# A change to a kernel

A Trainium2 kernel in raw Bass. Each change is traced through the code before it is run; then its result is given, and at the end why.

## The inputs

From the reference program:

~~~python
D_MODEL = 1024
BATCH = 1
SEQ = 2048
DEPTH = 1
DEC_BATCH = 1
DEC_SEQ = 32
PAST_LEN = 4096
CHUNK = 64
Q_BLOCK = 2 * CHUNK
HEAD_DIM = 64
D_R = D_MODEL // 2
D_F = D_MODEL - D_R
D_MIX = D_R + D_F
RWKV_HEADS = D_R // HEAD_DIM
FOX_HEADS = D_F // HEAD_DIM
DECAY_LORA = 64
A_LORA = 64
G_LORA = 128
RWKV_COLS = 3 * D_R + DECAY_LORA + A_LORA + G_LORA
FOX_COLS = 3 * D_F + FOX_HEADS + D_F
IN_COLS = RWKV_COLS + FOX_COLS
SHIFT = 2
N_EXPERTS = 32
N_GROUPS = 4
EXPERTS_PER_GROUP = N_EXPERTS // N_GROUPS
TOP_K = 2
D_EXPERT = D_MODEL // 2
MOE_BLOCK = 128
ALPHA = (2 * DEPTH) ** 0.25
BETA = (8 * DEPTH) ** -0.25
FORGET_BIAS = 3.0
LN_EPS = 1e-5
GN_EPS = 64e-5
QK_EPS = 1e-6
SCALE = HEAD_DIM ** -0.5
kernel_name = 'hybrid_rwkv7_fox_grouped_moe_stream_step'
~~~

The reference program's inputs, by name, type and shape:

~~~text
x_prompt: float32 [1, 2048, 1024]
x_sample: float32 [1, 32, 1024]
cache_fox_k: float32 [1, 1, 4096, 8, 64]
cache_fox_v: float32 [1, 1, 4096, 8, 64]
cache_fox_logf: float32 [1, 1, 4096, 8]
state_rwkv: float32 [1, 1, 8, 64, 64]
state_rwkv_shift: float32 [1, 1, 1, 1792]
w_in: float32 [1, 1024, 3848]
rwkv_mu: float32 [1, 1792]
rwkv_w0: float32 [1, 512]
rwkv_w2: float32 [1, 64, 512]
rwkv_a0: float32 [1, 512]
rwkv_a2: float32 [1, 64, 512]
rwkv_g2: float32 [1, 128, 512]
rwkv_k_k: float32 [1, 512]
rwkv_k_a: float32 [1, 512]
rwkv_r_k: float32 [1, 8, 64]
rwkv_lnx_w: float32 [1, 512]
rwkv_lnx_b: float32 [1, 512]
fox_b_f: float32 [1, 8]
fox_q_g: float32 [1, 64]
fox_k_g: float32 [1, 64]
w_out: float32 [1, 1024, 1024]
ln1_g: float32 [1, 1024]
ln1_b: float32 [1, 1024]
ln2_g: float32 [1, 1024]
ln2_b: float32 [1, 1024]
router_w: float32 [1024, 32]
router_b: float32 [32]
moe_w1: float32 [1, 32, 1024, 512]
moe_w3: float32 [1, 32, 1024, 512]
moe_w2: float32 [1, 32, 512, 1024]
~~~

## The kernel

This version passes the check below. Parts that the changes do not touch are left out, as marked.

~~~python
from contextlib import ExitStack
import concourse.bass as bass
from concourse import mybir
F32 = mybir.dt.float32
I32 = mybir.dt.int32
U32 = mybir.dt.uint32
ALU = mybir.AluOpType
ACT = mybir.ActivationFunctionType
AX_X = mybir.AxisListType.X
P = 128
D = 1024
KD = D // P
SEQ = 2048
NEW = 32
PAST = 4096
NT = SEQ // P
# ... lines 17 to 19 left out
DH = 64
DG = HEADS * DH
PAIRS = HEADS // 2
# ... lines 23 to 42 left out
    def __init__(self, sem, names, ahead=1):
        self.sem, self.names, self.ahead, self.at = sem, names, ahead, 0
        assert len(set(names)) == len(names)
    def begin(self, eng):
        eng.nop().then_inc(self.sem, self.ahead * len(self.names))
    def done(self, name):
        assert self.names[self.at % len(self.names)] == name, (self.names[self.at % len(self.names)], name)
        self.at += 1
        return self.sem, 1
    def after(self, name, t):
        return self.sem, (t + self.ahead) * len(self.names) + self.names.index(name) + 1
def hold(eng, sem):
    eng.sem_inc(sem, 1)
def begin_stores(eng, stored, per_tile=16):
# ... lines 57 to 64 left out
    keep = {}
    def sb(name, shape, dt=F32):
        keep[name] = ctx.enter_context(nc.sbuf_tensor(name, shape, dt))
        return keep[name]
    ready = ctx.enter_context(nc.semaphore("constants_ready"))
    keep["constants_ready"] = ready
    ident, ones, upto, before, after = (sb(n, [P, P]) for n in ("ident", "ones", "upto", "before", "after"))
    halves, causal = sb("halves", [P, P]), sb("causal", [P, P])
# ... lines 73 to 75 left out
    sb("logits", [P, TILES, EXPERTS])
# ... lines 77 to 79 left out
    sb("row", [P, TILES, 2], I32)
# ... lines 81 to 118 left out
def fox_projection(nc, io, keep):
    with ExitStack() as ctx:
        def sb(name, shape, dt=F32):
            return ctx.enter_context(nc.sbuf_tensor(name, shape, dt))
        def sem(name):
            return ctx.enter_context(nc.semaphore(name))
        psum = [ctx.enter_context(nc.psum_tensor(f"fp{b}", [P, 512], F32)) for b in range(8)]
        X, Q, K, V, G, S, T = psum[0:2], psum[2], psum[3], psum[4], psum[5], psum[6], psum[7]
# ... lines 127 to 142 left out
        negc = sb("f_negc", [P, HEADS])
        qT = sb("f_qT", [P, 2, DG])
        kT = sb("f_kT", [P, 2, DG])
        cT = sb("f_cT", [HEADS, 2, P])
# ... lines 147 to 161 left out
        block = ctx.enter_context(nc.Block())
# ... lines 163 to 206 left out
        def _(pool):
            pool.wait_ge(*xpe.after("xT1", NT - 2))
            pool.memset(x[:, 0, :], 0.0).then_inc(pool_ready, 1)
# ... lines 210 to 293 left out
        def _(eng):
# ... lines 295 to 300 left out
            def tile(t, slot, j):
# ... lines 302 to 329 left out
                eng.reciprocal(ss[:, 2, :], ss[:, 1, :]).then_inc(*dve.done("rs"))
                eng.wait_ge(*dve.after("rs", t))
                eng.wait_ge(*pe.after("qT", t - 1))
                for n, (name, out, g) in enumerate((("q", qn[:, :], qg), ("k", kn[:, slot, :], kg))):
                    heads = out.rearrange("p (h d) -> p h d", d=DH)
# ... lines 335 to 340 left out
                eng.wait_ge(*pe.after("cT", t))
                eng.tensor_copy(cT[:, slot, :], S[0:HEADS, 128:128 + P]).then_inc(*dve.done("cT"))
                eng.wait_ge(*pe.after("kT", t))
                eng.tensor_copy(kT[:, slot, :], T[:, :]).then_inc(*dve.done("kT"))
            with eng.Fori(0, NT // 2) as j:
                for slot in (0, 1):
                    tile(2 * j + slot, slot, j)
            eng.wait_ge(*dve.after("carry", NT - 1))
            eng.memset(carry[:, :], 0.0).then_inc(carry_zeroed, 1)
            eng.wait_ge(carry_zeroed, 3)
            tile(NT, 0, NT // 2)
# ... lines 352 to 362 stand in the diff
        g2 = sb("r_g2", [P, DG])
        mu = sb("r_mu", [P, RCH])
        par = sb("r_par", [P, 7, PAIRS])
        one_ka = sb("r_one_ka", [P, PAIRS])
        x = sb("r_x", [P, 2, D])
        xT = sb("r_xT", [P, KD, P])
        pr = sb("r_pr", [P, RCH, P + 1])
        last = sb("r_last", [P, RCH])
# ... lines 371 to 373 left out
        def quad(name):
# ... lines 375 to 406 left out
        cleared = sem("r_cleared")
# ... lines 408 to 439 left out
        def emptied(uses, engines, step, t):
            i = [u[0] for u in uses].index(step)
            found = []
            for b in uses[i][1]:
                before = [u for u in uses[:i] if b in u[1]]
                u = before[-1] if before else [u for u in uses if b in u[1]][-1]
                found.append(engines[u[2][0]].after(u[2][1], t if before else t - 1))
            return found
# ... lines 448 to 451 left out
        def eight(tile, at=0):
# ... lines 453 to 462 left out
        block = ctx.enter_context(nc.Block())
# ... lines 464 to 632 left out
            def turn(u, name, bank, src, made):
                eng.wait_ge(*made)
                pre_free(name, u)
                for p in range(PAIRS):
                    mm = eng.transpose(pre_bank(bank)[:, p * P:(p + 1) * P], src[:, p, :], ident)
                mm.then_inc(*pre.done(name))
# ... lines 639 to 991 left out
        def _(eng):
# ... lines 993 to 999 left out
            eng.tensor_tensor(eye[:, :], keep["ident"][:, 0:C], keep["ident"][:, C:P], ALU.add).then_inc(eye_made, 1)
            for c in (0, 1):
                h = half_of(c)
                eng.tensor_copy(earlier[h, 0, :], keep["before"][h, h])
                eng.tensor_copy(earlier[h, 1, :], keep["upto"][h, h])
                eng.tensor_copy(later[h, :], keep["after"][h, h])
# ... lines 1006 to 1056 left out
                put(pdve, "nmax", u, eng.tensor_scalar(nrm[:, :, :], nrm[:, :, :], 1e-12, None, ALU.max))
# ... lines 1058 to 1082 left out
            def values(u):
                shift(u, "v", pre.after("vT", u - 1))
# ... lines 1085 to 1094 left out
            def masked(u):
# ... lines 1096 to 1099 left out
                def row(m, n=C):
# ... lines 1101 to 1156 left out
            def rest(t, s, j, *names):
# ... lines 1158 to 1183 left out
            def tile(t, slot, j, first=False, following=True):
                u, s = t + 1, 1 - slot
                def before(*names):
# ... lines 1187 to 1223 left out
                if following:
                    received(u, s)
                    masked(u)
# ... lines 1227 to 1229 left out
                    eng.wait_ge(state_pe, 2)
                    eng.tensor_copy(st[:, :, :], PA[:, 1, 0:PAIRS * DH].rearrange("p (a v) -> p a v", a=PAIRS))\
                       .then_inc(state_dve, 1)
            run(eng, prepare, tile)
            rest(NT, 0, NT // 2, "yc", "ysq", "var", "rstd", "y1", "y2", "y3", "y4", "out")
# ... lines 1235 to 1453 stand in the diff
    HG = HEADS // 2
    with ExitStack() as ctx:
        def sb(name, shape, dt=F32):
            return ctx.enter_context(nc.sbuf_tensor(name, shape, dt))
        def sem(name):
            return ctx.enter_context(nc.semaphore(name))
        bank = [ctx.enter_context(nc.psum_tensor(f"sp{b}", [P, 512], F32)) for b in range(8)]
# ... lines 1461 to 1463 left out
        negc = sb("c_negc", [HEADS, NEW])
# ... lines 1465 to 1471 left out
        kT = sb("c_kT", [P, 2, DG])
        v = sb("c_v", [P, CT + 1, DG])
        logit = sb("c_logit", [P, 2, KEYS])
        nmax = sb("c_nmax", [P, 2])
        total = sb("c_total", [P, 2])
        inv = sb("c_inv", [P, 2])
        pn = sb("c_pn", [P, 2, 2, P])
        pT = sb("c_pT", [P, 2, 2, P])
# ... lines 1480 to 1482 left out
        v_loaded = sem("c_v_loaded")
        made = sem("c_made")
        ready = sem("c_ready")
# ... lines 1486 to 1490 left out
        turned = (bank[3], bank[7])
        final_pe = sem("c_final_pe")
        soft = sem("c_soft")
        exped = sem("c_exped")
# ... lines 1495 to 1499 left out
        block = ctx.enter_context(nc.Block())
# ... lines 1501 to 1503 left out
        def _(sp):
# ... lines 1505 to 1513 left out
            with sp.Fori(0, CT // 2) as j:
                for s in (0, 1):
                    row = sp.snap(j * (-2 * P) + (CT - 1 - s) * P)
# ... lines 1517 to 1536 left out
        def _(eng):
# ... lines 1538 to 1541 left out
            ident = keep["ident"][:, :]
# ... lines 1543 to 1555 left out
            def turn(n, s, turn_no):
                eng.wait_ge(k_loaded[s], 16 * (turn_no + 1))
                if not (isinstance(n, int) and n < 2):
                    eng.wait_ge(*tact.after("T", n - 2))
                for a in range(PAIRS):
                    mm = eng.transpose(turned[s][:, a * P:(a + 1) * P], kc[:, s, a * P:(a + 1) * P], ident)
                mm.then_inc(*tpe.done("T"))
# ... lines 1563 to 1594 left out
            eng.wait_ge(v_loaded, 16)
            def turn_p(n, s, w=P):
                if not (isinstance(n, int) and n < 2):
                    eng.wait_ge(*vact.after("T", n - 2))
# ... lines 1599 to 1601 left out
                mm.then_inc(*vtpe.done("T"))
            def values(n, s, stop, w=P):
                tile = CT - 1 - n if isinstance(n, int) else eng.snap(n * -1 + (CT - 1))
                eng.wait_ge(*vact.after("T", n))
# ... lines 1606 to 1613 left out
            with eng.Fori(0, CT // 2 - 1) as j:
                for s in (0, 1):
                    turn_p(2 * j + s + 1, 1 - s)
                    values(2 * j + s, s, False)
            turn_p(CT - 1, 1)
            values(CT - 2, 0, False)
            turn_p(CT, 0, NEW)
            values(CT - 1, 1, False)
# ... lines 1622 to 1627 stand in the diff
            def turned_keys(n, s):
                eng.wait_ge(*tpe.after("T", n))
                eng.wait_ge(*kpe.after("s", n - 2))
                eng.copy(kT[:, s, :], turned[s][:, :]).then_inc(*tact.done("T"))
            def keys(n, s):
                eng.wait_ge(*kpe.after("s", n))
                eng.copy(logit[:, :, bass.ds(n * P, P)], bank[4][:, 0:2 * P].rearrange("p (g t) -> p g t", g=2))\
# ... lines 1635 to 1644 left out
            eng.copy(logit[:, :, PAST:KEYS], bank[4][:, 0:2 * P].rearrange("p (g t) -> p g t", g=2)[:, :, 0:NEW])\
               .then_inc(exped, 1)
            for g in (0, 1):
                eng.wait_ge(soft, g + 1)
                eng.activation(logit[:, g, :], logit[:, g, :], ACT.Exp, bias=nmax[:, g:g + 1],
                               accum_out=total[:, g:g + 1]).then_inc(exped, 1)
            def values(n, s, w=P):
                eng.wait_ge(*vtpe.after("T", n))
                eng.wait_ge(*vpe.after("o", n - 2))
                eng.copy(pT[0:w, s, :, :], turned_p[s][0:w, 0:2 * P].rearrange("p (g t) -> p g t", g=2))\
                   .then_inc(*vact.done("T"))
# ... lines 1656 to 1660 left out
        def _(eng):
# ... lines 1662 to 1675 left out
            for h in range(HEADS):
                a, e = divmod(h, 2)
                rows, i = slice(e * DH, (e + 1) * DH), h % HG
# ... lines 1679 to 1686 left out
            def values(n, s, w=P):
                eng.wait_ge(*vtpe.after("T", n - 2))
                for g in (0, 1):
                    eng.tensor_scalar(pn[:, s, g, 0:w], logit[:, g, bass.ds(n * P, w)], inv[:, g:g + 1], None, ALU.mult)\
                       .then_inc(*vdve.done(f"p{g}"))
# ... lines 1692 to 1696 left out
            eng.tensor_copy(keep["fy"][0:NEW, NT, :], bank[5][0:NEW, :])
def normalise(eng, dve, held, act_after, z, stats, mv, std, t):
    for half in (0, 1):
# ... lines 1700 to 1710 left out
def mix(nc, io, keep):
    with ExitStack() as ctx:
        def sb(name, shape, dt=F32):
            return ctx.enter_context(nc.sbuf_tensor(name, shape, dt))
        def sem(name):
            return ctx.enter_context(nc.semaphore(name))
# ... lines 1717 to 1733 left out
        loaded = [sem(f"m_loaded{s}") for s in (0, 1)]
# ... lines 1735 to 1743 left out
        block = ctx.enter_context(nc.Block())
# ... lines 1745 to 1782 left out
        def _(eng):
            eng.memset(keep["fy"][NEW:2 * NEW, NT, :], 0.0).then_inc(rest_zeroed, 1)
            eng.memset(keep["fy"][DH:P, NT, :], 0.0).then_inc(rest_zeroed, 1)
            eng.wait_ge(rest_zeroed, 2)
            eng.wait_ge(*dve.after("z1", NT - 2))
            eng.memset(x[:, 0, :], 0.0).then_inc(rows_padded, 1)
# ... lines 1789 to 1854 left out
                eng.tensor_tensor(f[:, :].unsqueeze(1), keep["fy"][:, bass.ds(t, 1), :], og[:, slot, :].unsqueeze(1),
                                  ALU.mult).then_inc(*mdve.done("f"))
# ... lines 1857 to 1875 left out
        def sb(name, shape, dt=F32):
            return ctx.enter_context(nc.sbuf_tensor(name, shape, dt))
        def sem(name):
            return ctx.enter_context(nc.semaphore(name))
        before = [ctx.enter_context(nc.psum_tensor(f"t_before{s}", [P, 512], F32)) for s in (0, 1)]
        total = [ctx.enter_context(nc.psum_tensor(f"t_total{s}", [P, 512], F32)) for s in (0, 1)]
        rb = sb("t_rb", [P, EXPERTS])
        score, sel, selm, gm, both, rank, base = (sb("t_" + n, [P, TILES, EXPERTS]) for n in (
            "score", "sel", "selm", "gm", "both", "rank", "base"))
# ... lines 1885 to 1891 left out
        bias_loaded, scored, padded, ranked = sem("t_bias_loaded"), sem("t_scored"), sem("t_padded"), sem("t_ranked")
        steps = sem("t_steps")
# ... lines 1894 to 1896 left out
        block = ctx.enter_context(nc.Block())
        @block.sync
        def _(sp):
            with nc.allow_non_contiguous_dma(reason="one row for all partitions"):
                sp.dma_start(rb[:, :], io["router_b"].unsqueeze(0).broadcast_to([P, EXPERTS])).then_inc(bias_loaded, 16)
        @block.gpsimd
        def _(eng):
            eng.memset(gs[:, :, :], FAR).then_inc(padded, 1)
        @block.scalar
        def _(eng):
            eng.activation(score[:, :, :], keep["logits"][:, :, :], ACT.Sigmoid).then_inc(scored, 1)
        @block.tensor
        def _(eng):
            eng.wait_ge(picked, 1)
            cols = NT * EXPERTS
            for s, (rows, tiles) in enumerate(((P, slice(0, NT)), (NEW, slice(NT, TILES)))):
                n = (tiles.stop - tiles.start) * EXPERTS
                rhs = both[0:rows, tiles, :].rearrange("p t e -> p (t e)")
                eng.matmul(before[s][:, 0:n], keep["before"][0:rows, :], rhs, start=True, stop=True)
                eng.matmul(total[s][:, 0:n], keep["ones"][0:rows, :], rhs, start=True, stop=True).then_inc(ranked, 1)
# ... lines 1917 to 1979 left out
        def sb(name, shape, dt=F32):
            return ctx.enter_context(nc.sbuf_tensor(name, shape, dt))
        def sem(name):
            return ctx.enter_context(nc.semaphore(name))
# ... lines 1984 to 1986 left out
        end, first = sb("d_end", [P, EXPERTS]), sb("d_first", [P, EXPERTS])
# ... lines 1988 to 1995 left out
        count_i, count = sb("d_count_i", [P, P], I32), sb("d_count", [P, P])
# ... lines 1997 to 1999 left out
        numbered, steps, marked, placed = sem("d_numbered"), sem("d_steps"), sem("d_marked"), sem("d_placed")
        block = ctx.enter_context(nc.Block())
# ... lines 2002 to 2058 left out
        def _(eng):
            eng.wait_ge(marked, 1)
            for n in range(N2):
                rows = P if n < 2 * NT else NEW
                mm = eng.matmul(frames[:, 0:BLOCKS], in_row[0:rows, n, :], in_block[0:rows, n, :],
                                start=(n == 0), stop=(n == N2 - 1))
            mm.then_inc(placed, 1)
        @block.gpsimd
        def _(eng):
            eng.iota(count_i[:, :], pattern=[[1, P]], base=0, channel_multiplier=0).then_inc(numbered, 1)
            eng.wait_ge(numbered, 1)
            eng.iota(frame_i[:, :], pattern=[[P, TILES], [0, 2]], base=0, channel_multiplier=1).then_inc(numbered, 1)
def experts(nc, io, keep):
    with ExitStack() as ctx:
        def sb(name, shape, dt=F32):
            return ctx.enter_context(nc.sbuf_tensor(name, shape, dt))
        def sem(name):
            return ctx.enter_context(nc.semaphore(name))
# ... lines 2077 to 2109 left out
        block = ctx.enter_context(nc.Block())
# ... lines 2111 to 2307 left out
def combine(nc, io, keep):
    with ExitStack() as ctx:
        def sb(name, shape, dt=F32):
            return ctx.enter_context(nc.sbuf_tensor(name, shape, dt))
        def sem(name):
            return ctx.enter_context(nc.semaphore(name))
        SLOTS = 4
# ... lines 2315 to 2318 left out
        scaled = sb("z_scaled", [P, P])
        diag = sb("z_diag", [P, SLOTS, 2, P])
# ... lines 2321 to 2332 left out
        done = Steps(sem("z_done_steps"), ["gain", "out"])
        block = ctx.enter_context(nc.Block())
        HALF = D // 2
        def turn(t):
            return t % SLOTS, t // SLOTS
# ... lines 2338 to 2363 left out
        def _(eng):
            pool.begin(eng)
            def gather(t):
                s, _ = turn(t)
                rows = NEW if t == NT else P
# ... lines 2369 to 2429 left out
        def _(eng):
            dve.begin(eng)
            done.begin(eng)
            eng.tensor_scalar(scaled[:, :], keep["ident"][:, :], ALPHA, None, ALU.mult).then_inc(scaled_made, 1)
# ... lines 2434 to 2437 left out
            def finish(t):
                s, _ = turn(t)
                eng.wait_ge(*act.after("norm", t))
                put(done, "gain", t, eng.tensor_tensor(z[:, s, :], z[:, s, :], gain[:, :], ALU.mult))
                eng.tensor_tensor(z[:, s, 0:HALF], z[:, s, 0:HALF], offset[:, 0:HALF], ALU.add).then_inc(*done.done("out"))
            for t in range(TILES):
                s, _ = turn(t)
                eng.wait_ge(*pe.after("sum", t))
# ... lines 2446 to 2456 left out
            finish(NT)
def build(nc, io):
    with ExitStack() as ctx:
        keep = constants(nc, ctx)
        for name in ("w_rwkv", "w_out"):
            keep[name + "_loaded"] = ctx.enter_context(nc.semaphore(name + "_loaded"))
        with ExitStack() as inner:
            keep["w_rwkv"] = inner.enter_context(nc.sbuf_tensor("w_rwkv", [P, KD, RCOLS], F32))
# ... lines 2465 to 2473 stand in the diff
        dispatch(nc, io, keep)
        experts(nc, io, keep)
        combine(nc, io, keep)
_INS = ['x_prompt', 'x_sample', 'cache_fox_k', 'cache_fox_v', 'cache_fox_logf', 'state_rwkv', 'state_rwkv_shift',
        'w_in', 'rwkv_mu', 'rwkv_w0', 'rwkv_w2', 'rwkv_a0', 'rwkv_a2', 'rwkv_g2', 'rwkv_k_k', 'rwkv_k_a', 'rwkv_r_k',
        'rwkv_lnx_w', 'rwkv_lnx_b', 'fox_b_f', 'fox_q_g', 'fox_k_g', 'w_out', 'ln1_g', 'ln1_b', 'ln2_g', 'ln2_b',
        'router_w', 'router_b', 'moe_w1', 'moe_w3', 'moe_w2']
_OUTS = [('y_prompt', (1, SEQ, D), (1, SEQ, D)), ('y_sample', (1, NEW, D), (1, NEW, D)),
         ('p_k', (SEQ, DG), (1, 1, SEQ, HEADS, DH)), ('p_v', (SEQ, DG), (1, 1, SEQ, HEADS, DH)),
# ... lines 2483 to 2495 left out
    arrays, io = {}, {}
# ... lines 2497 to 2499 left out
        io[name] = nc.dram_tensor(f"in_{name}", a.shape, mybir.dt.from_np(a.dtype), kind="ExternalInput").ap()
    for name, shape, _ in _OUTS:
        io[name] = nc.dram_tensor(f"out_{name}", shape, F32, kind="ExternalOutput").ap()
    for name, shape, dt in _SCRATCH:
        io[name] = nc.dram_tensor(f"scratch_{name}", shape, dt, kind="Internal").ap()
# ... lines 2505 to 2507 left out
~~~

## The check

Each version is built for the chip and then run in the instruction-level simulator with its race detector on. The run must end, and the outputs must be finite and agree with the reference within bounds. A version can fail by a data race, a semaphore race, a deadlock, NaN or inf, wrong values, a read of memory that it has not written, or a refusal by the build. The simulator fills memory that was never written with NaN and refuses most reads of bytes that still belong to an earlier tile.

## Change 1, to the kernel above

~~~diff
--- before.py
+++ after.py
@@ -352,11 +352,13 @@
 C = 64
 LEVELS = 6
 def rwkv(nc, io, keep):
+    semaphores = []
     with ExitStack() as ctx:
         def sb(name, shape, dt=F32):
             return ctx.enter_context(nc.sbuf_tensor(name, shape, dt))
         def sem(name):
-            return ctx.enter_context(nc.semaphore(name))
+            semaphores.append(nc.alloc_semaphore(name=name))
+            return semaphores[-1]
         PA, PB, CA, CB = (ctx.enter_context(nc.psum_tensor(f"rp_{n}", [P, 2, 512], F32)) for n in ("pa", "pb", "ca", "cb"))
         w = keep["w_rwkv"]
         w2 = sb("r_w2", [P, DG])
@@ -1235,219 +1237,333 @@
             eng.wait_ge(state_pe, 3)
             eng.wait_ge(state_dma, 16)
             eng.tensor_copy(io_st[:, :, :], PA[0:DH, 0, :].rearrange("v (h k) -> v h k", h=HEADS)).then_inc(state_dve, 1)
+    nc.clear_and_free_semaphores(semaphores)
 def fox_prompt(nc, io, keep):
     with ExitStack() as ctx:
         def sb(name, shape, dt=F32):
             return ctx.enter_context(nc.sbuf_tensor(name, shape, dt))
         def sem(name):
             return ctx.enter_context(nc.semaphore(name))
-        logits = ctx.enter_context(nc.psum_tensor("a_logits", [P, SEQ], F32))
-        turned = [ctx.enter_context(nc.psum_tensor(f"a_turned{b}", [P, 512], F32)) for b in range(2)]
+        BANDS = NT // 2
+        LATE = 6 * P
+        HALF = SEQ // 2
+        V_PIECES = 4
+        slot_of_band = [0, 1] + [2 + b % 2 for b in range(2, BANDS)]
+        slot_base = [0, 6 * P, 20 * P, 74 * P]
+        slot_end = 136 * P
+        score = [[ctx.enter_context(nc.psum_tensor(f"a_score{c}{e}", [P, 512], F32)) for e in (0, 1)] for c in (0, 1)]
+        turned = [ctx.enter_context(nc.psum_tensor(f"a_turned{b}", [P, 512], F32)) for b in range(3)]
         oT = ctx.enter_context(nc.psum_tensor("a_oT", [P, 512], F32))
-        o = ctx.enter_context(nc.psum_tensor("a_o", [P, 512], F32))
-        q = sb("a_q", [DH + 1, 2, SEQ])
-        k = sb("a_k", [DH + 1, 2, SEQ])
-        v = sb("a_v", [P, 2, NT, DH])
-        halves_sb = sb("a_halves", [P, 2, P])
-        two_idents = sb("a_two_idents", [P, DH])
-        pr = sb("a_p", [P, 2, SEQ])
-        pT = sb("a_pT", [P, 2, SEQ])
-        nmax = sb("a_nmax", [P, 2])
-        total = sb("a_total", [P, 2])
-        inv = sb("a_inv", [P, 2])
+        q = sb("a_q", [P, 2, SEQ])
+        k = sb("a_k", [P, 2, SEQ])
+        v = sb("a_v", [P, NT, P])
+        negc = sb("a_negc", [P, 2, 2, SEQ])
+        diag = sb("a_diag", [P, 4, 2, P])
+        z = sb("a_z", [P, slot_end])
+        pT = sb("a_pT", [P, 4, 512])
+        low = sb("a_low", [P, 4, 2, 2, 5])
+        total = sb("a_total", [P, 4, 2, 4])
+        inv = sb("a_inv", [P, 2, 4])
+        sums = sb("a_sums", [P, 2, 4])
+        oT_sb = sb("a_oT_sb", [P, 2, 2 * P])
         fy = keep["fy"]
-        idents_stacked = sem("a_idents_stacked")
-        v_loaded = [sem(f"a_v_loaded{s}") for s in (0, 1)]
-        qk_loaded = [sem(f"a_qk_loaded{s}") for s in (0, 1)]
-        ones_set = sem("a_ones_set")
-        quads = [-(-(t + 1) // 4) for t in range(NT)]
-        all_quads = [(t, c) for t in range(NT) for c in range(quads[t])]
-        owner = {(t, c): 2 * c < quads[t] for t, c in all_quads}
-        half = SEQ // 2
-        first_col = [half * (t % 2) if (t + 1) * P <= half else 0 for t in range(NT)]
-        def tensor_steps():
-            done = set()
-            for t in range(NT + 1):
-                if t < NT and t not in done:
-                    yield "s", t, 0
-                if t > 0:
-                    for c in range(quads[t - 1]):
-                        yield "T", t - 1, c
-                        if c == 0 and t > 1:
-                            yield "f", t - 2, 0
-                        if c == quads[t - 1] - 1 and (t + 2) * P <= half:
-                            done.add(t + 1)
-                            yield "s", t + 1, 0
-                        if c > 0:
-                            yield "o", t - 1, c - 1
-                    yield "o", t - 1, quads[t - 1] - 1
-            yield "f", NT - 1, 0
-        pe_names = [{"s": f"s{t}", "T": f"T{t}_{c}", "o": f"o{t}", "f": f"f{t}"}[kind] for kind, t, c in tensor_steps()
-                    if kind != "o" or c == quads[t] - 1]
-        dve_names, act_names = [], []
-        for t in range(NT + 1):
-            if t < NT:
-                dve_names.append(f"max{t}")
-            if t > 1:
-                dve_names.append(f"f{t - 2}")
-            if t > 0:
-                for c in range(quads[t - 1]):
-                    (act_names if owner[t - 1, c] else dve_names).append(f"T{t - 1}_{c}")
-                dve_names += [f"inv{t - 1}", f"oT{t - 1}"]
-            if t < NT:
-                act_names.append(f"exp{t}")
-        dve_names.append(f"f{NT - 1}")
-        pe = Steps(sem("a_pe_steps"), pe_names, ahead=2)
-        act = Steps(sem("a_act_steps"), act_names)
-        dve = Steps(sem("a_dve_steps"), dve_names)
-        def logits_read(t, h):
-            if t == 0:
-                return act.after(f"exp{NT - 1}", h - 1)
-            return act.after(f"exp{t - 2 if (t + 1) * P <= half else t - 1}", h)
-        def emptied(n, h):
-            if n >= 2:
-                t, c = all_quads[n - 2]
-                return (act if owner[t, c] else dve).after(f"T{t}_{c}", h)
-            t, c = all_quads[n - 2]
-            return (act if owner[t, c] else dve).after(f"T{t}_{c}", h - 1)
+        early_loaded = [sem(f"a_early_loaded{s}") for s in (0, 1)]
+        late_loaded = [sem(f"a_late_loaded{s}") for s in (0, 1)]
+        v_loaded = [sem(f"a_v_loaded{p}") for p in range(V_PIECES)]
+        masked = sem("a_masked")
+        scored = sem("a_scored")
+        reduced = sem("a_reduced")
+        exped = sem("a_exped")
+        turned_done = sem("a_turned_done")
+        act_copied = sem("a_act_copied")
+        dve_copied = sem("a_dve_copied")
+        attended = sem("a_attended")
+        summed = sem("a_summed")
+        inverted = sem("a_inverted")
+        oT_read = sem("a_oT_read")
+        turned_back = sem("a_turned_back")
+        scaled = sem("a_scaled")
+        def chunks(t):
+            n = (t + 1) * P
+            return [(t, c, min(512, n - 512 * c)) for c in range(-(-n // 512))]
+        def schedule():
+            def score_groups(bands):
+                every = [x for b in bands for t in (2 * b, 2 * b + 1) for x in chunks(t)]
+                return [every[i:i + 2] for i in range(0, len(every), 2)]
+            ready = []
+            def scores(j, group):
+                yield "S", j, group
+                for t, c, m in group:
+                    if c == len(chunks(t)) - 1:
+                        ready.extend((h, t, e, j) for h in range(-(-(t + 1) * P // HALF)) for e in (0, 1))
+                        ready.sort()
+            def exps(n):
+                for h, t, e, j in ready[:n]:
+                    yield "E", j, t, e, h
+                del ready[:n]
+            lag, back = [], []
+            for group in score_groups((0, 1, 2)):
+                yield from scores(0, group)
+            yield from exps(len(ready))
+            for j in range(PAIRS):
+                for bands, following in (((0, 1, 2), (3,)), ((3,), (4,)), ((4,), (5,)), ((5,), (6,)), ((6,), (7,)),
+                                         ((7,), (0, 1, 2))):
+                    of = j + (bands[0] == 7)
+                    groups = score_groups(following) if of < PAIRS else []
+                    duos = [(b, i) for b in bands for i in range(0, 2 * b + 2, 2)]
+                    due = [g * (len(duos) - 2) // max(1, len(groups)) for g in range(len(groups))]
+                    for n, (b, i) in enumerate(duos):
+                        yield "T", j, b, i, "act"
+                        yield "T", j, b, i + 1, "dve"
+                        yield from exps(2)
+                        for g, at in enumerate(due):
+                            if at == n:
+                                yield from scores(of, groups[g])
+                        now, lag = lag, [(j, b, i), (j, b, i + 1)]
+                        yield from (("V", *x) for x in now)
+                        yield from back
+                        back = [("O", *x[:2]) for x in now if x[2] == 2 * x[1] + 1]
+                    yield from exps(len(ready))
+            yield from (("V", *x) for x in lag)
+            yield "O", PAIRS - 1, BANDS - 1
+        steps = list(schedule())
+        parts, read_at, last_read = [], {}, {}
+        chunk_no, unit_free, mask_no, mask_free = {}, [], {}, []
+        turn_no, slots, copy_of = {}, [], {}
+        exp_no, value_no, back_no = {}, {}, {}
+        for kind, j, *rest in steps:
+            if kind == "S":
+                for t, c, m in rest[0]:
+                    chunk_no[j, t, c] = len(chunk_no)
+                    last = c == len(chunks(t)) - 1
+                    pieces = ([("plain", 0, m - P * last)] if m > P * last else []) + ([("diag", m - P, P)] if last else [])
+                    for what, at, n in pieces:
+                        for e in (0, 1):
+                            parts.append((j, t, c, e, what))
+                            read_at[j, t, c, e, what] = len(parts)
+                    unit_free.append([read_at[j, t, c, e, pieces[-1][0]] for e in (0, 1)])
+                    if last:
+                        mask_no[j, t] = len(mask_no)
+                        mask_free.append(len(parts))
+                        last_read[j, t] = [len(parts) - 1, len(parts)]
+            elif kind == "E":
+                exp_no[(j, *rest)] = len(exp_no) + 1
+            elif kind == "T":
+                b, i, who = rest
+                turn_no[j, b, i] = len(slots)
+                mine = sum(s[1] == who for s in slots) + 1
+                slots.append((act_copied if who == "act" else dve_copied, who, mine))
+                copy_of[j, b, i] = (slots[-1][0], mine)
+            elif kind == "V":
+                value_no[(j, *rest)] = len(value_no) + 1
+            else:
+                back_no[j, rest[0]] = (len(slots), len(back_no) + 1)
+                slots.append((scaled, "back", len(back_no)))
+        turns_made = {key: n + 1 for n, key in enumerate(sorted(turn_no, key=turn_no.get))}
+        quads_seen = {key: n for n, key in enumerate(sorted(turn_no, key=turn_no.get))}
+        def cols(b, tt, e, a, m):
+            at = slot_base[slot_of_band[b]] + (tt * 2 * (2 * b + 1) + e * (2 * b + 1 + tt)) * P
+            return z[:, at + a:at + a + m]
+        def former_user(j, b):
+            if b >= 4:
+                return j, b - 2
+            if j == 0:
+                return None
+            return j - 1, {0: 0, 1: 1, 2: 6, 3: 7}[b]
         block = ctx.enter_context(nc.Block())
         @block.sync
         def _(sp):
-            with sp.Fori(0, PAIRS) as j:
+            def queries_and_keys(j):
+                par = j % 2
+                if j > 1:
+                    sp.wait_ge(reduced, last_read[j - 2, NT - 1][1])
+                for a, b, loaded in ((0, LATE, early_loaded[par]), (LATE, SEQ, late_loaded[par])):
+                    sp.dma_start(q[:, par, a:b], io["qT"][j, :, a:b]).then_inc(loaded, 16)
+                    sp.dma_start(k[:, par, a:b], io["kT"][j, :, a:b]).then_inc(loaded, 16)
+                    for e in (0, 1):
+                        sp.dma_start(negc[:, par, e, a:b], io["cT"][2 * j + e:2 * j + e + 1, a:b].broadcast_to([P, b - a]))\
+                          .then_inc(loaded, 16)
+            def values(j):
+                n = NT // V_PIECES
+                for p in range(V_PIECES):
+                    if j > 0:
+                        sp.wait_ge(attended, value_no[j - 1, BANDS - 1, (p + 1) * n - 1])
+                    with nc.allow_non_contiguous_dma(reason="two heads of a row"):
+                        sp.dma_start(v[:, p * n:(p + 1) * n, :], io["p_v"].rearrange("(n p) c -> p n c", p=P)
+                                     [:, p * n:(p + 1) * n, j * P:(j + 1) * P]).then_inc(v_loaded[p], 16)
+            queries_and_keys(0)
+            values(0)
+            queries_and_keys(1)
+            for j in range(1, PAIRS):
+                values(j)
+                if j + 1 < PAIRS:
+                    queries_and_keys(j + 1)
+        @block.gpsimd
+        def _(pool):
+            for kind, j, *rest in steps:
+                if kind != "S":
+                    continue
+                for t, c, m in rest[0]:
+                    if c < len(chunks(t)) - 1:
+                        continue
+                    par, n = j % 2, mask_no[j, t]
+                    pool.wait_ge((early_loaded if (t + 1) * P <= LATE else late_loaded)[par], 64 * (j // 2 + 1))
+                    if n > 3:
+                        pool.wait_ge(reduced, mask_free[n - 4])
+                    pool.tensor_tensor(diag[:, n % 4, :, :], negc[:, par, :, t * P:(t + 1) * P],
+                                       keep["causal"][:, :].unsqueeze(1).broadcast_to([P, 2, P]), ALU.add)\
+                        .then_inc(masked, 1)
+        @block.tensor
+        def _(eng):
+            ident = keep["ident"][:, :]
+            def scores(j, group):
+                par = j % 2
+                for t, c, m in group:
+                    if c == 0:
+                        eng.wait_ge((early_loaded if (t + 1) * P <= LATE else late_loaded)[par], 64 * (j // 2 + 1))
+                    n = chunk_no[j, t, c]
+                    for e in (0, 1):
+                        rows = slice(e * DH, (e + 1) * DH)
+                        if n > 1:
+                            eng.wait_ge(reduced, unit_free[n - 2][e])
+                        eng.matmul(score[n % 2][e][:, 0:m], q[rows, par, t * P:(t + 1) * P],
+                                   k[rows, par, c * 512:c * 512 + m], start=True, stop=True).then_inc(scored, 1)
+            def turn(j, b, i):
+                if i == 0 or i * P == HALF:
+                    tiles = (0, 1) if i < 2 * b + 1 else (1,)
+                    eng.wait_ge(exped, max(exp_no[j, 2 * b + tt, e, i * P // HALF] for tt in tiles for e in (0, 1)))
+                n = turn_no[j, b, i]
+                if n > 2:
+                    eng.wait_ge(slots[n - 3][0], slots[n - 3][2])
+                for tt in ((0, 1) if i < 2 * b + 1 else (1,)):
+                    for e in (0, 1):
+                        mm = eng.transpose(turned[n % 3][:, (2 * e + tt) * P:(2 * e + tt + 1) * P],
+                                           cols(b, tt, e, i * P, P), ident)
+                mm.then_inc(turned_done, 1)
+            def attend(j, b, i):
+                if i % 4 == 0 and b == i // 2:
+                    eng.wait_ge(v_loaded[i // 4], 16 * (j + 1))
+                if i == 0 and (j, b) != (0, 0):
+                    eng.wait_ge(oT_read, j * BANDS + b)
+                eng.wait_ge(*copy_of[j, b, i])
+                first = P if i == 2 * b + 1 else 0
+                r = quads_seen[j, b, i] % 4
                 for e in (0, 1):
-                    sp.wait_ge(*pe.after(f"s{NT - 1}", 2 * j + e - 2))
                     rows = slice(e * DH, (e + 1) * DH)
-                    sp.dma_start(q[0:DH, e, :], io["qT"][bass.ds(j, 1), rows, 0:SEQ].rearrange("a p t -> p (a t)"))\
-                      .then_inc(qk_loaded[e], 16)
-                    sp.dma_start(k[0:DH, e, :], io["kT"][bass.ds(j, 1), rows, 0:SEQ].rearrange("a p t -> p (a t)"))\
-                      .then_inc(qk_loaded[e], 16)
-                    sp.dma_start(k[DH:DH + 1, e, :], io["cT"][bass.ds(2 * j + e, 1), 0:SEQ]).then_inc(qk_loaded[e], 16)
-                    sp.wait_ge(*pe.after(f"o{NT - 1}", 2 * j + e - 2))
-                    sp.dma_start(v[:, e, :, :], io["p_v"].rearrange("(n p) c -> p n c", p=P)
-                                 [:, :, bass.ds(j * P + e * DH, DH)]).then_inc(v_loaded[e], 16)
-            sp.dma_start(keep["w_out"][:, :, :], io["w_out"][0].rearrange("(c p) n -> p c n", p=P))\
-              .then_inc(keep["w_out_loaded"], 16)
-        @block.gpsimd
-        def _(eng):
-            eng.memset(q[DH:DH + 1, :, :], 1.0).then_inc(ones_set, 1)
-        @block.tensor
-        def _(eng):
-            pe.begin(eng)
-            eng.wait_ge(ones_set, 1)
-            eng.wait_ge(idents_stacked, 1)
-            def head(h, e, j):
-                eng.wait_ge(qk_loaded[e], 48 * (j + 1))
-                def scores(t):
-                    if t != 1:
-                        eng.wait_ge(*logits_read(t, h))
-                    n, at = (t + 1) * P, first_col[t]
-                    for a in range(0, n, 512):
-                        m = min(512, n - a)
-                        last = a + m == n
-                        mm = eng.matmul(logits[:, at + a:at + a + m], q[:, e, t * P:(t + 1) * P], k[:, e, a:a + m],
-                                        start=True, stop=not last)
-                    eng.matmul(logits[:, at + n - P:at + n], keep["ident"][:, :], keep["causal"][:, :], start=False, stop=True)\
-                       .then_inc(*pe.done(f"s{t}"))
-                def turn(t, c):
+                    mm = eng.matmul(oT[rows, first:2 * P], v[:, i, rows], pT[:, r, e * 2 * P + first:(e + 1) * 2 * P],
+                                    start=(i == 0), stop=(i == 2 * b + 1))
+                mm.then_inc(attended, 1)
+            def turn_back(j, b):
+                n, count = back_no[j, b]
+                eng.wait_ge(oT_read, count)
+                eng.wait_ge(slots[n - 3][0], slots[n - 3][2])
+                for tt in (0, 1):
+                    mm = eng.transpose(turned[n % 3][:, tt * P:(tt + 1) * P], oT_sb[:, count % 2, tt * P:(tt + 1) * P], ident)
+                mm.then_inc(turned_back, 1)
+            for kind, *what in steps:
+                if kind == "S":
+                    scores(*what)
+                elif kind == "T":
+                    turn(*what[0:3])
+                elif kind == "V":
+                    attend(*what)
+                elif kind == "O":
+                    turn_back(*what)
+        def empty_turned(eng, copy, j, b, i):
+            eng.wait_ge(turned_done, turns_made[j, b, i])
+            n, quad = turn_no[j, b, i], quads_seen[j, b, i]
+            if quad > 3:
+                eng.wait_ge(attended, quad - 3)
+            if i < 2 * b + 1:
+                return copy(pT[:, quad % 4, :], turned[n % 3][:, :])
+            return copy(pT[:, quad % 4, :].rearrange("p (e t) -> p e t", e=2)[:, :, P:2 * P],
+                        turned[n % 3][:, :].rearrange("p (e t) -> p e t", e=2)[:, :, P:2 * P])
+        @block.scalar
+        def _(eng):
+            def exponent(j, t, e, h):
+                b, tt = divmod(t, 2)
+                s = slot_of_band[b]
+                n = (t + 1) * P
+                a, m = h * HALF, min(HALF, n - h * HALF)
+                eng.wait_ge(reduced, last_read[j, t][e])
+                prev = former_user(j, b)
+                if prev is not None:
+                    eng.wait_ge(inverted, prev[0] * BANDS + prev[1] + 1)
+                lowest = low[:, s, tt, e, len(chunks(t)):len(chunks(t)) + 1] if n % 512 != P else \
+                    low[:, s, tt, e, len(chunks(t)) - 1:len(chunks(t))]
+                eng.activation(cols(b, tt, e, a, m), cols(b, tt, e, a, m), ACT.Exp, bias=lowest, scale=-1.0,
+                               accum_out=total[:, s, h, 2 * tt + e:2 * tt + e + 1]).then_inc(exped, 1)
+            for kind, *what in steps:
+                if kind == "E":
+                    exponent(*what)
+                elif kind == "T" and what[3] == "act":
+                    empty_turned(eng, eng.copy, *what[0:3]).then_inc(act_copied, 1)
+        @block.vector
+        def _(eng):
+            def reduce(j, group):
+                par = j % 2
+                for t, c, m in group:
+                    b, tt = divmod(t, 2)
+                    s = slot_of_band[b]
+                    last = c == len(chunks(t)) - 1
+                    n = chunk_no[j, t, c]
+                    prev = former_user(j, b)
                     if c == 0:
-                        eng.wait_ge(*act.after(f"exp{t}", h))
-                    n = all_quads.index((t, c))
-                    eng.wait_ge(*emptied(n, h))
-                    for i in range(min(4, t + 1 - 4 * c)):
-                        mm = eng.transpose(turned[n % 2][:, i * P:(i + 1) * P],
-                                           pr[:, t % 2, (4 * c + i) * P:(4 * c + i + 1) * P], keep["ident"][:, :])
-                    mm.then_inc(*pe.done(f"T{t}_{c}"))
-                def attend(t, c):
-                    if c == 0:
-                        eng.wait_ge(*(dve.after(f"oT{t - 1}", h) if t else dve.after(f"oT{NT - 1}", h - 1)))
-                        if t == 0:
-                            eng.wait_ge(v_loaded[e], 16 * (j + 1))
-                    eng.wait_ge(*(act if owner[t, c] else dve).after(f"T{t}_{c}", h))
-                    for i in range(4 * c, min(4 * c + 4, t + 1)):
-                        side = slice(i % 2 * DH, (i % 2 + 1) * DH)
-                        mm = eng.matmul(oT[side, 0:P], v[:, e, i, :], pT[:, t % 2, i * P:(i + 1) * P],
-                                        start=(i < 2), stop=(i >= t - 1))
-                    if c == quads[t] - 1:
-                        mm.then_inc(*pe.done(f"o{t}"))
-                def turn_back(t):
-                    eng.wait_ge(*dve.after(f"oT{t}", h))
-                    eng.wait_ge(*(dve.after(f"f{t - 1}", h) if t else dve.after(f"f{NT - 1}", h - 1)))
-                    rows = P if t else DH
-                    eng.matmul(o[:, 0:DH], halves_sb[0:rows, t % 2, :], two_idents[0:rows, :], start=True, stop=True)\
-                       .then_inc(*pe.done(f"f{t}"))
-                for kind, t, c in tensor_steps():
-                    if kind == "f":
-                        turn_back(t)
-                    elif kind == "s":
-                        scores(t)
-                    elif kind == "T":
-                        turn(t, c)
-                    else:
-                        attend(t, c)
-            with eng.Fori(0, PAIRS) as j:
-                for e in (0, 1):
-                    head(2 * j + e, e, j)
-        def empty_quad(eng, copy, t, c, h):
-            n = min(4, t + 1 - 4 * c) * P
-            eng.wait_ge(*pe.after(f"T{t}_{c}", h))
-            eng.wait_ge(*(pe.after(f"o{t - 2}", h) if t > 1 else pe.after(f"o{NT - 2 + t}", h - 1)))
-            return copy(pT[:, t % 2, 4 * c * P:4 * c * P + n], turned[all_quads.index((t, c)) % 2][:, 0:n])
-        @block.scalar
-        def _(eng):
-            act.begin(eng)
-            def head(h, e, j):
-                for t in range(NT + 1):
-                    if t > 0:
-                        for c in range(quads[t - 1]):
-                            if owner[t - 1, c]:
-                                empty_quad(eng, eng.copy, t - 1, c, h).then_inc(*act.done(f"T{t - 1}_{c}"))
-                    if t < NT:
-                        n = (t + 1) * P
-                        eng.wait_ge(*dve.after(f"max{t}", h))
-                        prev = (t - 2, h) if t > 1 else (NT - 2 + t, h - 1)
-                        eng.wait_ge(*pe.after(f"o{prev[0]}", prev[1]))
-                        eng.wait_ge(*dve.after(f"inv{prev[0]}", prev[1]))
-                        eng.activation(pr[:, t % 2, 0:n], logits[:, first_col[t]:first_col[t] + n], ACT.Exp, bias=nmax[:, t % 2:t % 2 + 1],
-                                       accum_out=total[:, t % 2:t % 2 + 1]).then_inc(*act.done(f"exp{t}"))
-            with eng.Fori(0, PAIRS) as j:
-                for e in (0, 1):
-                    head(2 * j + e, e, j)
-        @block.vector
-        def _(eng):
-            eng.tensor_tensor(two_idents[:, :], keep["ident"][:, 0:DH], keep["ident"][:, DH:P], ALU.add)\
-               .then_inc(idents_stacked, 1)
-            dve.begin(eng)
-            def head(h, e, j):
-                def finish(t):
-                    eng.wait_ge(*pe.after(f"f{t}", h))
-                    eng.wait_ge(*dve.after(f"inv{t}", h))
-                    eng.tensor_scalar(fy[:, t, bass.ds(h * DH, DH)], o[:, 0:DH], inv[:, t % 2:t % 2 + 1], None,
-                                      ALU.mult).then_inc(*dve.done(f"f{t}"))
-                for t in range(NT + 1):
-                    if t < NT:
-                        n = (t + 1) * P
-                        eng.wait_ge(*pe.after(f"s{t}", h))
-                        prev = (t - 2, h) if t > 1 else (NT - 2 + t, h - 1)
-                        eng.wait_ge(*act.after(f"exp{prev[0]}", prev[1]))
-                        eng.tensor_reduce(nmax[:, t % 2:t % 2 + 1], logits[:, first_col[t]:first_col[t] + n], AX_X,
-                                          ALU.max, negate=True).then_inc(*dve.done(f"max{t}"))
-                    if t > 1:
-                        finish(t - 2)
-                    if t > 0:
-                        u = t - 1
-                        for c in range(quads[u]):
-                            if not owner[u, c]:
-                                empty_quad(eng, eng.tensor_copy, u, c, h).then_inc(*dve.done(f"T{u}_{c}"))
-                        eng.wait_ge(*act.after(f"exp{u}", h))
-                        eng.reciprocal(inv[:, u % 2:u % 2 + 1], total[:, u % 2:u % 2 + 1])\
-                           .then_inc(*dve.done(f"inv{u}"))
-                        eng.wait_ge(*pe.after(f"o{u}", h))
-                        rows = P if u else DH
-                        eng.tensor_copy(halves_sb[0:rows, u % 2, :], oT[0:rows, 0:P]).then_inc(*dve.done(f"oT{u}"))
-                finish(NT - 1)
-            with eng.Fori(0, PAIRS) as j:
-                for e in (0, 1):
-                    head(2 * j + e, e, j)
+                        eng.wait_ge((early_loaded if (t + 1) * P <= LATE else late_loaded)[par], 64 * (j // 2 + 1))
+                        if prev is not None:
+                            eng.wait_ge(turned_done, turns_made[(*prev, 2 * prev[1] + 1)])
+                    plain = m - P * last
+                    step = c
+                    for what, at, width in (("plain", 0, plain), ("diag", plain, P)):
+                        if not width or (what == "diag" and not last):
+                            continue
+                        for e in (0, 1):
+                            if what == "plain" or not plain:
+                                eng.wait_ge(scored, 2 * n + 1 + e)
+                            if what == "diag":
+                                eng.wait_ge(masked, mask_no[j, t] + 1)
+                            if step > 0:
+                                before = (j, t, c, e, "plain") if what == "diag" and plain else (j, t, c - 1, e, "plain")
+                                eng.wait_ge(reduced, read_at[before])
+                            a = c * 512 + at
+                            eng.tensor_tensor_reduce(
+                                out=cols(b, tt, e, a, width), in0=score[n % 2][e][:, at:at + width],
+                                in1=negc[:, par, e, a:a + width] if what == "plain" else diag[:, mask_no[j, t] % 4, e, :],
+                                scale=-1.0, scalar=low[:, s, tt, e, step - 1:step] if step > 0 else 3.0e38,
+                                op0=ALU.add, op1=ALU.min, accum_out=low[:, s, tt, e, step:step + 1]).then_inc(reduced, 1)
+                        step += 1
+            def read_oT(j, b):
+                s, count = slot_of_band[b], j * BANDS + b + 1
+                eng.wait_ge(attended, value_no[j, b, 2 * b + 1])
+                if count > 2:
+                    eng.wait_ge(turned_back, count - 2)
+                eng.tensor_copy(oT_sb[:, count % 2, :], oT[:, 0:2 * P]).then_inc(oT_read, 1)
+                eng.wait_ge(exped, max(n for x, n in exp_no.items() if x[0] == j and x[1] // 2 == b))
+                if count > 2:
+                    eng.wait_ge(scaled, count - 2)
+                if 2 * b >= HALF // P:
+                    eng.tensor_tensor(sums[:, count % 2, :], total[:, s, 0, :], total[:, s, 1, :], ALU.add).then_inc(summed, 1)
+                    eng.wait_ge(summed, j * (BANDS // 2) + b - BANDS // 2 + 1)
+                    eng.reciprocal(inv[:, count % 2, :], sums[:, count % 2, :]).then_inc(inverted, 1)
+                else:
+                    eng.reciprocal(inv[:, count % 2, :], total[:, s, 0, :]).then_inc(inverted, 1)
+            def scale(j, b):
+                n, count = back_no[j, b]
+                eng.wait_ge(turned_back, count)
+                eng.wait_ge(inverted, count)
+                eng.tensor_tensor(fy[:, 2 * b:2 * b + 2, j * P:(j + 1) * P].rearrange("p t (e d) -> p t e d", e=2),
+                                  turned[n % 3][:, 0:2 * P].rearrange("p (t e d) -> p t e d", t=2, e=2),
+                                  inv[:, count % 2, :].rearrange("p (t e) -> p t e", t=2).unsqueeze(3)
+                                  .broadcast_to([P, 2, 2, DH]), ALU.mult).then_inc(scaled, 1)
+            for kind, *what in steps:
+                if kind == "S":
+                    reduce(*what)
+                elif kind == "T" and what[3] == "dve":
+                    empty_turned(eng, eng.tensor_copy, *what[0:3]).then_inc(dve_copied, 1)
+                elif kind == "V" and what[2] == 2 * what[1] + 1:
+                    read_oT(*what[0:2])
+                elif kind == "O":
+                    scale(*what)
 def fox_sample(nc, io, keep):
     CT = PAST // P
     KEYS = PAST + NEW
@@ -1622,6 +1738,8 @@
             values(CT, 0, True, NEW)
         @block.scalar
         def _(eng):
+            eng.dma_start(keep["w_out"][:, :, :], io["w_out"][0].rearrange("(c p) n -> p c n", p=P))\
+               .then_inc(keep["w_out_loaded"], 16)
             tact.begin(eng)
             kact.begin(eng)
             vact.begin(eng)
@@ -2465,9 +2583,9 @@
             fox_projection(nc, io, keep)
             rwkv(nc, io, keep)
         with ExitStack() as inner:
-            keep["w_out"] = inner.enter_context(nc.sbuf_tensor("w_out_sb", [P, KD, D], F32))
             keep["fy"] = inner.enter_context(nc.sbuf_tensor("fy", [P, TILES, DG], F32))
             fox_prompt(nc, io, keep)
+            keep["w_out"] = inner.enter_context(nc.sbuf_tensor("w_out_sb", [P, KD, D], F32))
             fox_sample(nc, io, keep)
             mix(nc, io, keep)
         route(nc, io, keep)
~~~

### Trace

1. The hunks, in order.
 - `rwkv`: `sem` uses `nc.alloc_semaphore`; `nc.clear_and_free_semaphores(semaphores)` follows the `with`.
 - `fox_prompt`: rewritten. Eight PSUM banks (`score` 4, `turned` 3, `oT` 1), a flat `z`, `negc`, `diag`, `pT`, `low`, `total`, and 21 semaphores, all driven by one static step list.
 - `fox_sample`: the scalar engine issues the `w_out` load.
 - `build`: `w_out` is allocated after `fox_prompt`.

2. Semaphore lifetime in `rwkv`. Do users of the cleared semaphores still run? The call stands after the `with`, so `ctx` has closed the `Block`. Could a clear meet a first increment in `fox_prompt` on a reused number? The printed lines show neither a barrier in the call nor one at Block entry. The other phases release semaphores through context exit, whose body is unseen too. This stays open as a dependence on the builder; no printed line shows a conflict.

3. Space. In KiB: `q` 16, `k` 16, `v` 8, `negc` 32, `diag` 4, `z` 136·128·4 = 68, `pT` 8, `oT_sb` 2, small tiles about 0.5, `fy` 34: 188.5. The Trainium skill's SBUF page gives about 208 usable. The printed constants take about 6; some are left out. `w_out` (32) no longer coexists with `fox_prompt`'s own tiles. PSUM is exactly 8 banks.

4. The `z` layout. Band b needs 2(2b+1)+2(2b+2) = 8b+6 tiles. Band 0 takes 6, band 1 takes 14 (to 20), slot 2 holds at most band 6's 54 (to 74), slot 3 at most band 7's 62 (to 136). The bases match, so no tile overruns a slot.

5. Loads. Each `early_loaded`/`late_loaded` use collects q, k and two `negc` rows: 64, and waits ask `64 * (j // 2 + 1)`. Could j=2's increments satisfy a j=0 wait? They follow `sp.wait_ge(reduced, last_read[j - 2, NT - 1][1])`, and that reduction needs PE's scores and Pool's mask, whose waits came earlier. Tile 6 waits only on late; does it lack early columns of `k`? Each engine already waited on early at an earlier tile of that pair (Pool and DVE included). `v` piece p is first used at i=4p with b=i//2: (0,0), (4,2), (8,4), (12,6), each with its wait. Its refill waits for band 7's `attended` at i=4p+3, the last reader.

6. Scores and reductions. Tile 0: one chunk, m=128, no plain part, diag at step 0 with initial 3e38. Tile 4 (640): plain 512 at step 0, diag at step 1. Tile 15: plain steps 0 to 3, diag at step 4, the last of five `low` columns. Does ACT choose the right column? `n % 512 != P` selects index L when the last chunk has a plain part, else L−1: index 1 for tile 4, 4 for tile 15. These agree.
 `scored` rises once per matmul, so `2 * n + 1 + e` is right, since PE completes matmuls in order. `parts` lists plain e0, plain e1, diag e0, diag e1, exactly DVE's loop; PE reuses a bank after `unit_free[n - 2][e]`. The chained `low` scalar is guarded by `eng.wait_ge(reduced, read_at[before])`, as the skill's VectorE page requires for a same-engine read-after-write.
 Operands: one PSUM input and one SBUF input on DVE; Pool touches SBUF only. K=64 row tiles for e=0 and e=1 write different banks, which PSUM's row-tile rule needs.

7. Arithmetic. `z` becomes −(score + cT row + mask) and `low` its minimum, minus the maximum logit. `ACT.Exp` with `scale=-1.0` and that bias gives exp(logit − max). The old path added the same cT row through a ones row, and the same `causal` through `ident`, so sign and orientation hold. A sign error was the suspicion; the double negation removes it.

8. Schedule, first trips. Duos are (0,0), (1,0), (1,2), (2,0), (2,2), (2,4). n=0: T(0,0), T(0,1). n=1: T(1,0), T(1,1), V(0,0), V(0,1). n=2: T(1,2), T(1,3), V(1,0), V(1,1), O(0). n=3 contains V(1,3); n=4 has O(1).
 `attend(1,0)` waits `oT_read` ≥ 1, raised at V(0,1). `read_oT` of band 2 (count 3) wants `turned_back` ≥ 1 and `scaled` ≥ 1, both from O(0). No wait reaches forward.
 A middle trip: phase (3,) scores band 4 in three groups, due 0,0,1. DVE needs `turned_done` for (2,5), issued in the previous phase. Band 4's E steps need `inverted` of band 2, raised at V(2,5) in n=0; those E steps start at n=1.
 Pair boundary: V(j,7,14) and V(j,7,15) come at n=0 of j+1; band 3's scores there need only the earlier T(j,7,15), and its E steps begin at n=1. O(j,7) follows V(j+1,0,1), whose `read_oT` wants only O(j,6). The tail yields V(3,7,14), V(3,7,15), then O(3,7). No cycle appears.

9. Rings. `turned[n % 3]` waits on `slots[n - 3]`, in step order with O included; the first O has n=6. `pT[quad % 4]` waits `attended` ≥ quad−3, which is quad−4's attend. `diag` number n waits for mask n−4's last part. `oT_sb` and `inv` alternate on count under `turned_back` and `scaled` ≥ count−2. `total` is rewritten after the former user's `inverted`; `low` after its `turned_done`, which follows its exps. `sums` then `reciprocal` is guarded by `summed`, j·4+b−3, which is 1 at j=0, b=4.

10. `oT` accumulation. The last key tile covers only columns 128:256, so could columns 0:128 lack `stop`? The skill's PSUM page says `last_mm` has no observable effect on hardware. e=0 and e=1 lie in different quadrants, so one `start` cannot clear the other's bits. For i=2b+1 only the tt=1 half is transposed, copied and multiplied, so unwritten `turned` columns are never read.

11. The result layout. `turned[0:256]` is (t e d), `inv` is (t e) through `2 * tt + e`, and `fy` rows split as (e d). They agree for all four heads-by-tile combinations of a band.

12. `w_out`. The scalar queue may issue a plain DMA. The new address may overlay `q` and `k`; `fox_prompt`'s block and all its readers have closed. `w_out_loaded` still belongs to `build`. `mix`'s wait on it is left out but untouched.

13. Weighing. No printed access lacks an order and every count agrees. The riskiest new access is DVE overwriting a `z` slot two bands later, closed by `eng.wait_ge(turned_done, turns_made[(*prev, 2 * prev[1] + 1)])`. What stays open is the clear after `rwkv`, and whether the builder takes `tensor_tensor_reduce` as written. The forecast is a pass.

Verdict before the run: it passes the check (chance of passing: 77 in 100).

### Result

The version failed with a semaphore race.

~~~text
SemaphoreRace: PE (I-8653) waits for semaphore $119 a_early_loaded0 >= 64 but is not ordered after Pool (I-8394) (cleared it to 0), which can make it false again: on hardware the wait may pass before that, after it, or never.
~~~

## Trying a fix

The message says that PE's wait `a_early_loaded0 >= 64` on semaphore $119 is not ordered after Pool's clear of that number. Step 2 of the trace raised this possibility and left it open. The new line `nc.clear_and_free_semaphores(semaphores)` puts the clear on Pool behind the closed `Block` of `rwkv` and returns the numbers; `fox_prompt` then draws $119 again for `early_loaded[0]`. SP may issue its loads, and PE may wait, while Pool has yet to clear, so the four increments of 16 could be erased. A repair must order every engine's first wait and increment on a reused number after the clear. A barrier of all engines directly behind the clear does so for every recycled number, in this phase and later ones; ordering PE alone would leave SP's increments exposed. No other clear is printed.

~~~diff
--- before.py
+++ after.py
@@ -1239,4 +1239,5 @@
             eng.tensor_copy(io_st[:, :, :], PA[0:DH, 0, :].rearrange("v (h k) -> v h k", h=HEADS)).then_inc(state_dve, 1)
     nc.clear_and_free_semaphores(semaphores)
+    nc.all_engine_barrier()
 def fox_prompt(nc, io, keep):
     with ExitStack() as ctx:
~~~

With the barrier behind the clear, SP's loads and PE's wait for 64 both follow the zero, as do the uses of the other recycled numbers. No count or tile changes, and recycling stays. Two risks remain: the name of the builder's barrier stands in no printed line, and the run stopped at the first waits of `fox_prompt`, so a later fault there could still show. The trace found none, so a pass is likelier. Chance of passing: 80 in 100.

The patched version passed the check.

The pass confirms that the builder takes `nc.all_engine_barrier()` and that ordering the engines behind the clear was enough; the patched version was not run on a chip. The fault is cured, and the reuse of the numbers stays. Given up is any overlap of `fox_prompt`'s start with the clear. The same barrier could stand in `build` behind `rwkv(nc, io, keep)`. "the run stopped at the first waits" was an inference from the message, which names PE's wait `a_early_loaded0 >= 64`.

## Why change 1 failed

The deciding rule is the message's: a wait and a clear that can make it false again must be ordered; here the wait belongs to the phase behind the clear, so it had to come after the clear. Before the change no printed line of `rwkv` made an explicit clear call; its semaphores came from `ctx.enter_context(nc.semaphore(name))`, whose exit is not printed, and that version passed.

A chip can be harmed (not run). The engines run in parallel and synchronize only through semaphores. An increment landing before the clear is lost and PE can wait for ever, or a leftover count of 64 or more, if there is one, lets PE read `q` and `k` before they land.

The trace in hindsight. Step 2 reached the place and asked the right question, whether a clear could meet "a first increment in `fox_prompt` on a reused number". It left the question open with "no printed line shows a conflict", and step 13 still forecast a pass. An unproved order should have counted as missing. The remark that "The other phases release semaphores through context exit" proved nothing about the new explicit call.

Step 5 counted 64 correctly but assumed that each semaphore starts at 0 and stays uncleared. Step 13's "No printed access lacks an order" does not hold for these semaphores. Its other doubt, `tensor_tensor_reduce`, was no fault: the patched version keeps it as written and passes.

To carry over. When a change clears and frees semaphores between two phases, check that the clear is ordered after the old phase's last wait and increment, and that every engine's first wait and increment on a reused number is ordered after the clear, for example by a barrier of all engines directly behind it.
